# A change to a kernel

A Trainium2 kernel in raw Bass. Each change is traced through the code before it is run; then its result is given, and at the end why.

## The inputs

From the reference program:

~~~python
D_MODEL = 1024
BATCH = 1
SEQ = 512
DEPTH = 2
CTX_LEN = 256
GRID_W = 64
N_MIXERS = 2
N_HEADS = 8
HEAD_DIM = 64
V_DIM = 2 * HEAD_DIM
QK_WIDTH = N_HEADS * 2 * HEAD_DIM
V_WIDTH = N_HEADS * V_DIM
ROPE_THETA = 10000.0
ROPE_PAIRS = HEAD_DIM // 4
N_FOURIER_GROUPS = 4
FOURIER_GROUP = D_MODEL // N_FOURIER_GROUPS
D_FF = 2816
N_MOD = 9
Q_BLOCK = 128
EPS = 1e-6
N_ATTN_LAYERS = (DEPTH + N_MIXERS - 1) // N_MIXERS
N_FOURIER_LAYERS = DEPTH // N_MIXERS
DEPTH_2 = 1
NSA_HEADS = 8
NSA_KV_HEADS = 2
NSA_GROUP = NSA_HEADS // NSA_KV_HEADS
SWA_HEADS = 8
SWA_KV_HEADS = 2
SWA_GROUP = SWA_HEADS // SWA_KV_HEADS
NSA_WIDTH = NSA_HEADS * HEAD_DIM
SWA_WIDTH = SWA_HEADS * HEAD_DIM
NSA_KV_WIDTH = NSA_KV_HEADS * HEAD_DIM
SWA_KV_WIDTH = SWA_KV_HEADS * HEAD_DIM
CMP_LEN = 32
CMP_STRIDE = 16
CMP_HIDDEN = 256
SLC_LEN = 64
SLC_TOPK = 8
NSA_WINDOW = 256
SLC_QUERY_CHUNK = 64
SWA_WINDOW = 128
BAND_BLOCK = 128
N_GROUPS = 4
EXPERTS_PER_GROUP = 8
EXPERT_TOPK = 2
EXPERT_FF = 256
def setup_inputs(seed=0):
    out = dict(first_inputs(seed))
    for name, value in second_inputs(seed + 1).items():
        if name != "x":
            out[name + "_2"] = value
    return out
def setup_inputs(seed=0):
    import zlib
    import numpy as np
    out = dict(_drawn_inputs(seed))
    spreads = {}
    factors = {'attn_q_g': 4.855,
     'attn_k_g': 4.042,
     'attn_lam_q1': 3.201,
     'attn_lam_k1': 3.914,
     'attn_lam_q2': 3.43,
     'attn_lam_k2': 5.482,
     'norm_mix_g_2': 4.053,
     'cmp_pos_k_2': 6.729,
     'b_group_2': 27.456,
     'b_expert_2': 20.81,
     'norm_final_g_2': 8.048,
     'cmp_pos_v_2': 5.382,
     'sinks_2': 8.0,
     'norm_ffn_g_2': 5.878}
    for name, (base, spread) in spreads.items():
        noise = np.random.default_rng([zlib.crc32(name.encode()), seed]).standard_normal(out[name].shape)
        drawn = base * np.exp(spread * noise) if base else spread * noise
        out[name] = jnp.asarray(drawn.astype(out[name].dtype))
    for name, factor in factors.items():
        out[name] = (out[name] * factor).astype(out[name].dtype)
    return out
~~~

## The kernel

This version passes the check below. Parts that the changes do not touch are left out, as marked.

~~~python
from contextlib import ExitStack
import numpy as np
import concourse.bass as bass
from concourse import mybir
F32 = mybir.dt.float32
F32R = mybir.dt.float32r
ALU = mybir.AluOpType
ACT = mybir.ActivationFunctionType
AX_X = mybir.AxisListType.X
ds = bass.ds
P = 128
D = 1024
KD = D // P
NX = 512
NY = 256
NT = NX + NY
FF = 2816
KF = FF // P
NMOD = 9
EPS = 1e-6
CMP_LEN, CMP_STRIDE, CMP_HIDDEN = 32, 16, 256
CMP_BLOCKS = NX // CMP_STRIDE - CMP_LEN // CMP_STRIDE + 1
NSA_WINDOW, SWA_WINDOW = 256, 128
EXPERTS, GROUPS = 32, 4
CAP = 64
EXTRAS = 2 * NX // CAP
MOE_BLOCKS = EXPERTS + EXTRAS
PAIRS = MOE_BLOCKS // 2
NO_ROW = 32768
GU_SLOTS, DN_SLOTS = 4, 7
HEADS = 8
HD = 64
KT = NT // P
LAMBDA_INIT = 0.2
SLOTS = 3
SLOT = 2 * KD * P
FF_PARTS = ((6, 6, 6, 4), (12, 10))
class Count:
    def __init__(self, ctx, nc, name):
        self.sem = ctx.enter_context(nc.semaphore(name))
        self.at = 0
class Ring:
    def __init__(self, ctx, nc):
        self.buf = ctx.enter_context(nc.sbuf_tensor("weights", [P, SLOTS, SLOT], F32))
        self.landed = [ctx.enter_context(nc.semaphore(f"slab_landed{s}")) for s in range(SLOTS)]
        self.used = [ctx.enter_context(nc.semaphore(f"slab_used{s}")) for s in range(SLOTS)]
        self.n = [0] * SLOTS
    def view(self, s, *dims):
        size = int(np.prod(dims))
        names = "abcd"[:len(dims)]
        flat = self.buf[:, s, 0:size]
        if len(dims) == 1:
# ... lines 53 to 63 stand in the diff
        build(nc, io, ctx)
def build(nc, io, ctx):
    def sb(name, shape, at=ctx, dtype=F32):
        return at.enter_context(nc.sbuf_tensor(name, shape, dtype))
    def count(name):
        return Count(ctx, nc, name)
    ring = Ring(ctx, nc)
    ps = ctx.enter_context(nc.psum_tensor("ps", [P, 8, 512], F32))
    xy = sb("xy", [P, KD, NT])
    ones = sb("ones", [P, P])
    eps = sb("eps", [P, 1])
    mods = [sb(f"mods{i}", [P, NMOD * KD, 2 - i]) for i in range(2)]
    mod_gain = [sb(f"mod_gain{i}", [P, 3, KD, 2 - i]) for i in range(2)]
    bmod = sb("bmod", [P, NMOD * KD, 2])
    normg = sb("normg", [P, 3 * KD, 2])
    mod_sum = sb("mod_sum", [P, 2, 3, 2])
    tmp = sb("tmp", [P, 2, NT])
    rstd = tmp[:, 1, :]
    bones = sb("bones", [P, P])
    ident = sb("ident", [P, P])
    rot = sb("rot", [P, 3, P])
    qkg = sb("qkg", [P, 2])
    lamt = sb("lamt", [P, 8])
    subg = sb("subg", [P, 2])
    stat = sb("stat", [P, 2, 8])
    gains2 = sb("gains2", [P, 3, KD, 1])
    dist = tmp[:].rearrange("p a n -> p (a n)")[:, 0:1152]
    dist_c = sb("dist_c", [P, 4, CMP_BLOCKS])
    slopes = sb("slopes", [P, 16])
    sinks = sb("sinks", [P, 8])
    gates = sb("gates", [P, HEADS, 3, 4])
    stat2 = sb("stat2", [P, 2, 4, 16])
    kc_sb = sb("kc", [P, CMP_BLOCKS])
    vc_sb = sb("vc", [CMP_BLOCKS, 2, HD])
    slot_rows = ctx.enter_context(nc.sbuf_tensor("slot_rows", [P, 2, PAIRS], mybir.dt.uint32))
    extra_rows = ctx.enter_context(nc.sbuf_tensor("extra_rows", [P, EXTRAS], mybir.dt.uint32))
    share = sb("share", [P, 2, NX // P])
    def gate_up_slot(j):
        a = (2, 3, 1, 0)[j % GU_SLOTS]
        return big[:, a * 4 * D:(a + 1) * 4 * D]
    def down_slot(j):
        a = j % DN_SLOTS
        if a == 0:
            return rope[:].rearrange("p a n -> p (a n)")
        return ring.buf[:, a - 1, :] if a < 4 else hbuf[:, (a - 4) * 2 * D:(a - 3) * 2 * D]
    def load_expert(sync, j, gate_up=True, down=True):
        e = ORDER[j]
        if gate_up:
            sync.dma_start(gate_up_slot(j), io["w_exp_gu"][e]).then_inc(gu_landed[j % GU_SLOTS].sem, 16)
        if down:
            sync.dma_start(down_slot(j), io["w_exp_dn"][e]).then_inc(dn_landed[j % DN_SLOTS].sem, 16)
    def xin(n):
        return work[:, 8 * D:9 * D] if n % 2 == 0 else tmp[:].rearrange("p a n -> p (a n)")[:, 0:D]
    hbuf = h = big = work = rope = mod_w = cond_row = None
    def stage_buffers(tag, which=("big", "work"), own=None):
        nonlocal hbuf, h, big, work, rope, mod_w, cond_row
        own = ExitStack() if own is None else own
        if "big" in which:
            big = sb("big" + tag, [P, 16 * D], own)
            rope = sb("rope" + tag, [P, 4, NX], own)
        if "work" not in which:
            return own
        hbuf = sb("hbuf" + tag, [P, KD * NT], own)
        h = hbuf[:].rearrange("p (k n) -> p k n", k=KD)
        work = sb("work" + tag, [P, 12 * NT], own)
        mod_w = [work[:, b * 3 * D:(b + 1) * 3 * D].rearrange("p (a k) -> p a k", a=3) for b in range(2)]
        cond_row = work[:, 6 * D:8 * D].rearrange("p (c k) -> p c k", c=2)
        return own
    loaded = count("inputs_loaded")
    tables = count("tables_landed")
    proj_done = [count(f"head_product{s}") for s in range(2)]
    raw_done = [count(f"head_copied{s}") for s in range(2)]
    hss_done = [count(f"head_square_sums{s}") for s in range(2)]
    hroot = [count(f"head_roots{s}") for s in range(2)]
    t1_done = [count(f"rope_cos_part{s}") for s in range(2)]
    head_done = [count(f"head_normalised{s}") for s in range(2)]
    staged = [count(f"head_staged{s}") for s in range(2)]
    score_done = [count(f"scores{s}") for s in range(2)]
    max_done = [count(f"score_max{s}") for s in range(2)]
    exp_done = [count(f"exponentials{s}") for s in range(2)]
    prob_done = [count(f"probabilities{s}") for s in range(2)]
    turn_done = [count(f"turned{s}") for s in range(2)]
    turn_ev = [count(f"turned_copied{s}") for s in range(2)]
    pv_done = [count(f"values_product{s}") for s in range(2)]
    o_done = [count(f"output_copied{s}") for s in range(2)]
    const_set = count("constants_set")
    silu_done = count("condition_silu")
    mod_landed = [count(f"mod_weights_landed{b}") for b in range(2)]
    mod_summed = count("mod_sums")
    mod_used = [count(f"mod_stored{b}") for b in range(2)]
    small_landed = count("mod_tables_landed")
    dve_chain = count("vector_step")
    sq_done = count("squares")
    ss_done = count("square_sums")
    root_done = count("roots")
    rstd_done = count("inverse_roots")
    scaled = count("scaled")
    shifted = count("shifted")
    silu_g = [count(f"gate_silu{s}") for s in range(2)]
    act_done = [count(f"hidden{s}") for s in range(2)]
    down_done = [count(f"down_product{s}") for s in range(2)]
    added = [count(f"residual_added{s}") for s in range(2)]
    out_done = count("out_stored")
    high_done = [count(f"weights_high_part{s}") for s in range(2)]
    slab_done = [count(f"slab_product{s}") for s in range(2)]
    hidden_high = [count(f"hidden_high_part{s}") for s in range(2)]
    hidden_low = [count(f"hidden_low_part{s}") for s in range(2)]
    in_high = count("input_high_part")
    in_low = count("input_low_part")
    room_act = count("hidden_room_found")
    counted = count("assignments_counted")
    rows_cleared = count("row_buffers_cleared")
    rows_stored = count("token_rows_stored")
# ... lines 177 to 184 stand in the diff
    hidden_mm = count("expert_gate_and_up_products")
    gate_done = count("expert_gate_silu")
    hidden_done = count("expert_hidden")
    hidden_turned = count("expert_hidden_turned")
    hidden_copied = count("expert_hidden_copied")
    y_mm = count("expert_down_products")
    y_by_act = count("pair_result_copied_by_scalar")
    y_by_vec = count("pair_result_copied_by_vector")
    y_stored = [count(f"pair_result_stored{b}") for b in range(2)]
    y_read = [count(f"results_read{i}") for i in range(NX // P)]
    room = count("staging_room_found")
    def step(ins):
        ins.then_inc(dve_chain.sem, 1)
        dve_chain.at += 1
    def steps_done(eng):
        eng.wait_ge(dve_chain.sem, dve_chain.at)
    def prefetch(sync, first, used):
        for s, src in first:
            sync.wait_ge(ring.used[s], used[s])
            sync.dma_start(ring.buf[:, s, 0:src.shape[1]], src).then_inc(ring.landed[s], 16)
    def first_gu(name, i):
        return [(s, io[name + "_gu"][i, s]) for s in range(2)]
    def open_counts(eng, counts):
        for c in counts:
            eng.sem_inc(c.sem, 1)
            c.at = 1
    mod_product = ps[:, 6:8, :].rearrange("p b n -> p (b n)")
    def load_mod(sync, i, b, tile, n):
        sync.dma_start(mod_w[b][:, 0:n], io["w_mod"][i, ds(tile, n)].rearrange("a p k -> p a k"))\
            .then_inc(mod_landed[b].sem, 16)
    def sum_mod(vector, i, b, tile, n, landed, sums):
        conds = 2 - i
        vector.wait_ge(mod_landed[b].sem, landed)
        for j in range(n):
            for c in range(conds):
                last = c == conds - 1
                if not last:
                    vector.wait_ge(mod_summed.sem, sums - n * conds + j * conds)
                vector.tensor_tensor_reduce(mod_w[b][:, j, :] if last else mod_product, mod_w[b][:, j, :],
                                            cond_row[:, c, :], 1.0, 0.0, ALU.mult, ALU.add,
                                            mod_sum[:, b, j, c:c + 1]).then_inc(mod_summed.sem, 1)
        vector.wait_ge(mod_summed.sem, sums)
        at = ds(tile, n)
        vector.tensor_tensor(mods[i][:, at, :], mod_sum[:, b, 0:n, 0:conds], bmod[:, at, 0:conds], ALU.add)\
            .then_inc(mod_used[b].sem, 1)
    def gains_of_mods(vector, i, norms, gates):
        for b in range(2):
            vector.wait_ge(mod_used[b].sem, mod_used[b].at)
        for j in norms:
            a = (3 * j + 1) * KD
            step(vector.scalar_tensor_tensor(mod_gain[i][:, j], mods[i][:, a:a + KD, :], 1.0,
                                             normg[:, j * KD:(j + 1) * KD, 0:2 - i], ALU.add, ALU.mult))
        halve(vector, i, gates)
    def halve(vector, i, gates):
        for j in gates:
            g = mods[i][:, j * KD:(j + 1) * KD, :]
            step(vector.tensor_scalar(g, g, 0.5, None, ALU.mult))
        steps_done(vector)
    MOD_TURN = ((3, 2), (3, 3))
    MOD_BEFORE = [NMOD * KD - KF // 2 * sum(n) for n in MOD_TURN]
    def mod_groups(i):
        return [(g % 2, 3 * g, min(3, MOD_BEFORE[i] - 3 * g)) for g in range(-(-MOD_BEFORE[i] // 3))]
    def sum_first_mods(vector, i):
        for b, tile, n in mod_groups(i):
            mod_landed[b].at += 16
            mod_summed.at += n * (2 - i)
            sum_mod(vector, i, b, tile, n, mod_landed[b].at, mod_summed.at)
            mod_used[b].at += 1
    def start(nxt):
        with nc.Block() as block:
            @block.sync
            def _(sync):
                sync.dma_start(cond_row, io["cond"]).then_inc(loaded.sem, 16)
                groups = mod_groups(0)
                for g, (b, tile, n) in enumerate(groups):
                    if g >= 2:
                        sync.wait_ge(mod_used[b].sem, g // 2)
                    load_mod(sync, 0, b, tile, n)
                    if g == 1:
                        sync.dma_start(bmod[:], io["b_mod"][0]).then_inc(small_landed.sem, 16)
# ... lines 265 to 342 left out
    def split_ahead(eng, phases, split, item, before=None):
# ... lines 344 to 358 left out
    def feed_forward(name, i, cols, gain, shift, gate, nxt, mod=None):
# ... lines 360 to 373 left out
        for c, tiles in enumerate(cuts):
            phases.append(("gate_up", tiles // 2, n, first // 2, tiles, io[name + "_gu"], first, (0, SLOT)))
            n += tiles // 2
            phases.append(("down", dturns, n, c * dturns, tiles, io[name + "_d"], 0, (first * P, (first + tiles) * P)))
# ... lines 378 to 380 left out
        n0 = list(ring.n)
# ... lines 382 to 628 left out
    def attention_tables(block):
# ... lines 630 to 637 left out
        def _(vector):
# ... lines 639 to 653 left out
            lam_at.append(lam_sum)
# ... lines 655 to 661 left out
    def head_inputs(block, which, dst, nxt):
# ... lines 663 to 665 left out
        n0 = list(ring.n)
# ... lines 667 to 772 left out
    def values(block, V, nxt):
        turns, C = 2, 2 * P
        n0 = list(ring.n)
# ... lines 776 to 1008 left out
    def project_residual(block, w, src, gate, nxt, ready, experts_ahead=False):
        turns = 2
        n0 = list(ring.n)
# ... lines 1012 to 1118 left out
    def mixer_inputs(gain, F, G, full, split_h, split_w):
# ... lines 1120 to 1125 left out
        n0 = list(ring.n)
# ... lines 1127 to 1357 left out
    def branches(block, F, V2, kcT, vc, Oa, Ob):
# ... lines 1359 to 1397 left out
        def _(pe):
# ... lines 1399 to 1426 left out
            def weigh(t, b, q):
# ... lines 1428 to 1433 left out
                for br in (1, 2, 3):
                    n = width(br, q) // P
                    for a in range(n):
                        jobs.append((7 if br == 3 else 6,
# ... lines 1438 to 1606 left out
    def merge(block, Oab, G, U, nxt, ready):
        turns = 2
        w = io["w_ab"]
        n0 = list(ring.n)
# ... lines 1611 to 1659 left out
    def router_tables():
        o, tabs = 4 * D, []
        for name in ROUTER:
            n = int(np.prod(io[name].shape[1:]))
            dst = work[:, o:o + n]
            tabs.append((dst.rearrange("p (k n) -> p k n", k=KD) if name == "w_route" else dst, io[name], tables))
            o += n
        return tabs
    def route():
        TT = NX // P
        NE, NG, PER = EXPERTS, GROUPS, EXPERTS // GROUPS
# ... lines 1671 to 1673 left out
        wr, rb, rev, base, slot_no, before, slot_table = (dst for dst, _, _ in router_tables())
        o = [4 * D + sum(int(np.prod(dst.shape[1:])) for dst, _, _ in router_tables())]
        slot_in_pair, pair_first = slot_table[:, 0:P], slot_table[:, P:P + PAIRS + 1]
        row_ids = slot_table[:, P + PAIRS + 1:P + PAIRS + 1 + 4 * TT].rearrange("p (a c) -> p a c", a=2)
        partition = slot_table[:, P + PAIRS + 1 + 4 * TT:P + PAIRS + 2 + 4 * TT]
# ... lines 1679 to 1694 left out
        reached = part(NA * (PAIRS + 1)).rearrange("p (c n) -> p c n", c=NA)
        in_pair = part(NA * PAIRS).rearrange("p (c n) -> p c n", c=NA)
        pair_no, place = part(NA), part(NA)
        placed = part(NA * P).rearrange("p (c n) -> p c n", c=NA)
        ids = part(NA * 2 * PAIRS).rearrange("p (c n) -> p c n", c=NA)
        rowsf = part(2 * PAIRS)
# ... lines 1701 to 1707 left out
        with nc.Block() as block:
            @block.sync
            def _(sync):
# ... lines 1711 to 1713 left out
                for j in range(4, DN_SLOTS):
                    if ORDER[j] < EXPERTS:
                        load_expert(sync, j, gate_up=False)
            @block.vector
            def _(vector):
# ... lines 1719 to 1735 left out
                mark.append(dve_chain.at)
# ... lines 1737 to 1752 left out
                mark.append(dve_chain.at)
                each(lambda i: vector.tensor_tensor(v[:, i, 7:8], v[:, i, 5:6], v[:, i, 3:4], ALU.subtract))
                mark.append(dve_chain.at)
# ... lines 1756 to 1762 left out
                mark.append(dve_chain.at)
                vector.wait_ge(counted.sem, c0 + 2)
                step(vector.tensor_tensor(past[0:NE], slot_no[0:NE, 0:EXTRAS], ps[0:NE, 1, 2 * P:2 * P + EXTRAS], ALU.is_ge))
                mark.append(dve_chain.at)
# ... lines 1767 to 1781 left out
                step(vector.tensor_tensor(reached, slot.unsqueeze(2).to_broadcast([P, NA, PAIRS + 1]),
                                          pair_first.unsqueeze(1).to_broadcast([P, NA, PAIRS + 1]), ALU.is_ge))
                steps_done(vector)
                step(vector.reduce_sum(pair_no, reached[:, :, 1:PAIRS + 1], AX_X))
                step(vector.tensor_tensor(in_pair, reached[:, :, 0:PAIRS], reached[:, :, 1:PAIRS + 1], ALU.subtract))
                steps_done(vector)
                step(vector.scalar_tensor_tensor(place, pair_no, -float(P), slot, ALU.mult, ALU.add))
                for a in range(2):
                    step(vector.tensor_tensor(ids[:, :, a * PAIRS:(a + 1) * PAIRS], in_pair,
                                              row_ids[:, a, :].unsqueeze(2).to_broadcast([P, NA, PAIRS]), ALU.mult))
# ... lines 1792 to 1794 left out
                mark.append(dve_chain.at)
# ... lines 1796 to 1800 left out
                step(vector.tensor_scalar(rowsf, ps[:, 4, 0:2 * PAIRS], float(NO_ROW), None, ALU.add))
                steps_done(vector)
                step(vector.tensor_copy(slot_rows[:].rearrange("p a n -> p (a n)"), rowsf))
                mark.append(dve_chain.at)
# ... lines 1805 to 1821 left out
            def _(pe):
# ... lines 1823 to 1837 left out
                        pe.matmul(nearer[:, i, :], before if j == i else ones[:], hot[:, j, :],
                                  start=(j == 0), stop=(j == i))
                for i in range(TT):
                    mm = pe.matmul(ps[0:NE, 1, P:2 * P], hot[:, i, :], ones[:], start=(i == 0), stop=(i == TT - 1))
                mm.then_inc(counted.sem, 1)
                pe.wait_ge(dve_chain.sem, mark[3])
                pe.matmul(ps[0:NE, 1, 2 * P:3 * P], before[0:NE, 0:NE], extra[0:NE], start=True, stop=False)
                pe.matmul(ps[0:NE, 1, 2 * P:3 * P], ident[0:NE, 0:NE], extra[0:NE], start=False, stop=True)
                pe.matmul(ps[:, 1, 3 * P:3 * P + NE], extra[0:NE], before[0:NE, 0:NE], start=True, stop=True)\
                    .then_inc(counted.sem, 1)
                pe.wait_ge(dve_chain.sem, mark[4])
                pe.matmul(ps[:, 0, 0:EXTRAS], ones[0:NE, :], past[0:NE], start=True, stop=True)\
                    .then_inc(counted.sem, 1)
                pe.wait_ge(turn_ev[0].sem, v0 + TT)
                pe.wait_ge(dve_chain.sem, mark[5])
                for c in range(NA):
                    mm = pe.matmul(ps[:, 4, 0:2 * PAIRS], placed[:, c, :], ids[:, c, :], start=(c == 0), stop=(c == NA - 1))
                mm.then_inc(counted.sem, 1)
            @block.gpsimd
            def _(gpsimd):
                for b in range(2):
                    gpsimd.memset(xin(b), 0.0).then_inc(rows_cleared.sem, 1)
                gpsimd.wait_ge(rows_cleared.sem, 2)
                gpsimd.wait_ge(rows_stored.sem, 16 * TT)
                gpsimd.wait_ge(dve_chain.sem, mark[6])
                for n in range(2):
                    gather_rows(gpsimd, n)
        tables.at += 16 * len(ROUTER)
        proj_done[0].at += TT
        exp_done[0].at += 2 * TT
        turn_done[0].at += TT
        turn_ev[0].at += TT
        counted.at += 4
    def gather_rows(gpsimd, n):
        gpsimd.indirect_dma_start(xin(n), None, io["token_rows"],
                                  bass.IndirectOffsetOnAxis(slot_rows[:, 0, SEQ[n]:SEQ[n] + 1], 0),
                                  bounds_check=NX - 1, oob_is_err=False).then_inc(x_landed[n % 2].sem, 16)
    def experts():
        NP = PAIRS
        HF = D // 2
        gT = work[:, 0:D].rearrange("p (k n) -> p k n", k=KD)
        y = [work[:, (1 + b) * D:(2 + b) * D] for b in range(2)]
        gate = [work[:, 3 * D + b * 2 * P:3 * D + (b + 1) * 2 * P] for b in range(2)]
        hidden = [work[:, 3 * D + (2 + b) * 2 * P:3 * D + (3 + b) * 2 * P] for b in range(2)]
        act = [work[:, 4 * D + b * 2 * P:4 * D + (b + 1) * 2 * P].rearrange("p (f n) -> p f n", f=2) for b in range(2)]
        rows_ps = ps[:, 0:2, :].rearrange("p b n -> p (b n)")
        turned_ps = ps[:, 4, 0:2 * P]
        y_ps = ps[:, 5:7, :].rearrange("p b n -> p (b n)")
        def in_order(turn, gate_up, hidden_turn, down):
            turn(0)
            for n in range(NP):
                gate_up(n)
                if n + 1 < NP:
                    turn(n + 1)
                hidden_turn(n)
                down(n)
        with nc.Block() as block:
            @block.sync
            def _(sync):
                for j in range(4, MOE_BLOCKS):
                    e = ORDER[j]
                    if e >= EXPERTS:
                        continue
                    sync.wait_ge(hidden_mm.sem, (j - GU_SLOTS) // 2 + 1)
                    load_expert(sync, j, down=False)
                    if j >= DN_SLOTS:
                        sync.wait_ge(y_mm.sem, (j - DN_SLOTS) // 2 * 2 + 2)
                        load_expert(sync, j, gate_up=False)
            @block.gpsimd
            def _(gpsimd):
                def scatter_rows(n):
                    for c in (y_by_act, y_by_vec):
                        gpsimd.wait_ge(c.sem, n + 1)
                    gpsimd.indirect_dma_start(io["pair_rows"], bass.IndirectOffsetOnAxis(slot_rows[:, 1, SEQ[n]:SEQ[n] + 1], 0),
                                              y[n % 2], None, bounds_check=2 * NX - 1, oob_is_err=False)\
                        .then_inc(y_stored[n % 2].sem, 16)
                def load_extras(n):
                    for j in (2 * n, 2 * n + 1):
                        c = ORDER[j] - EXPERTS
                        gpsimd.wait_ge(hidden_mm.sem, (j - GU_SLOTS) // 2 + 1)
# ... lines 1918 to 1930 stand in the diff
                        gather_rows(gpsimd, n + 2)
                    if n > 0:
                        scatter_rows(n - 1)
                    if n + 2 < NP and SEQ[n + 2] >= EXPERTS // 2:
                        load_extras(n + 2)
                scatter_rows(NP - 1)
            @block.tensor
# ... lines 1938 to 1944 stand in the diff
                def turn(n):
                    pe.wait_ge(x_landed[n % 2].sem, 16 * (n // 2 + 1))
                    if n > 0:
                        for c in (rows_by_act, rows_by_vec):
                            pe.wait_ge(c.sem, n)
                    for k in range(KD):
                        mm = pe.transpose(rows_ps[:, k * P:(k + 1) * P], xin(n)[:, k * P:(k + 1) * P], ident[:])
                    mm.then_inc(rows_turned.sem, 1)
                def gate_up(n):
                    weights_landed(2 * n, GU_SLOTS, gu_landed, extra_gu_landed)
                    weights_landed(2 * n + 1, GU_SLOTS, gu_landed, extra_gu_landed)
                    for c in (rows_by_act, rows_by_vec):
                        pe.wait_ge(c.sem, n + 1)
                    if n >= 2:
                        pe.wait_ge(hidden_done.sem, n - 1)
                    for k in range(KD):
                        for b in range(2):
                            w = gate_up_slot(2 * n + b).rearrange("p (k n) -> p k n", k=KD)
                            mm = pe.matmul(ps[b * CAP:(b + 1) * CAP, 2 + n % 2, :], gT[:, k, b * CAP:(b + 1) * CAP],
                                           w[:, k, :], start=(k == 0), stop=(k == KD - 1))
                    mm.then_inc(hidden_mm.sem, 1)
                def hidden_turn(n):
                    pe.wait_ge(hidden_done.sem, n + 1)
                    if n > 0:
                        pe.wait_ge(hidden_copied.sem, n)
                    for f in range(2):
                        mm = pe.transpose(turned_ps[:, f * P:(f + 1) * P], hidden[n % 2][:, f * P:(f + 1) * P], ident[:])
                    mm.then_inc(hidden_turned.sem, 1)
                def down(n):
                    weights_landed(2 * n, DN_SLOTS, dn_landed, extra_dn_landed)
                    weights_landed(2 * n + 1, DN_SLOTS, dn_landed, extra_dn_landed)
                    pe.wait_ge(hidden_copied.sem, n + 1)
                    if n > 0:
                        for c in (y_by_act, y_by_vec):
                            pe.wait_ge(c.sem, n)
                    for a in range(2):
                        for f in range(2):
                            for b in range(2):
                                w = down_slot(2 * n + b).rearrange("p (f n) -> p f n", f=2)
                                mm = pe.matmul(y_ps[b * CAP:(b + 1) * CAP, a * HF:(a + 1) * HF],
                                               act[n % 2][:, f, b * CAP:(b + 1) * CAP], w[:, f, a * HF:(a + 1) * HF],
                                               start=(f == 0), stop=(f == 1))
                        mm.then_inc(y_mm.sem, 1)
                in_order(turn, gate_up, hidden_turn, down)
            @block.scalar
            def _(scalar):
                def turn(n):
                    scalar.wait_ge(rows_turned.sem, n + 1)
                    if n > 0:
                        scalar.wait_ge(hidden_mm.sem, n)
                    scalar.activation(gT[:, 0:KD // 2, :].rearrange("p k n -> p (k n)"), rows_ps[:, 0:HF], ACT.Copy)\
                        .then_inc(rows_by_act.sem, 1)
                def gate_up(n):
                    scalar.wait_ge(hidden_mm.sem, n + 1)
                    if n >= 2:
                        scalar.wait_ge(hidden_done.sem, n - 1)
                    scalar.activation(gate[n % 2], ps[:, 2 + n % 2, 0:2 * P], ACT.Silu).then_inc(gate_done.sem, 1)
                def hidden_turn(n):
                    pass
                def down(n):
                    scalar.wait_ge(y_mm.sem, 2 * n + 1)
                    if n >= 2:
                        scalar.wait_ge(y_stored[n % 2].sem, 16 * (n // 2))
                    scalar.activation(y[n % 2][:, 0:HF], y_ps[:, 0:HF], ACT.Copy).then_inc(y_by_act.sem, 1)
                in_order(turn, gate_up, hidden_turn, down)
            @block.vector
            def _(vector):
                def turn(n):
                    vector.wait_ge(rows_turned.sem, n + 1)
                    if n > 0:
                        vector.wait_ge(hidden_mm.sem, n)
                    vector.tensor_copy(gT[:, KD // 2:KD, :].rearrange("p k n -> p (k n)"), rows_ps[:, HF:D])\
                        .then_inc(rows_by_vec.sem, 1)
                def gate_up(n):
                    vector.wait_ge(gate_done.sem, n + 1)
                    if n >= 2:
                        vector.wait_ge(hidden_turned.sem, n - 1)
                    vector.tensor_tensor(hidden[n % 2], gate[n % 2], ps[:, 2 + n % 2, 2 * P:4 * P], ALU.mult)\
                        .then_inc(hidden_done.sem, 1)
                def hidden_turn(n):
# ... lines 2025 to 2034 left out
    def combine():
# ... lines 2036 to 2040 left out
        with nc.Block() as block:
            @block.sync
            def _(sync):
                for b in range(2):
                    sync.wait_ge(y_stored[b].sem, 16 * (PAIRS // 2))
# ... lines 2046 to 2151 left out
def layouts(a):
# ... lines 2153 to 2217 left out
    L["b_route"] = np.broadcast_to(np.concatenate([a["b_group_2"][0], a["b_expert_2"][0]]), (P, GROUPS + EXPERTS))
    L["rev"] = np.broadcast_to(np.arange(EXPERTS, 0, -1, dtype=np.float32), (P, EXPERTS))
    gu = np.concatenate([a["w_gate_e_2"][0], a["w_up_e_2"][0]], axis=2)
    L["w_exp_gu"] = gu.reshape(EXPERTS, KD, P, 4 * P).transpose(0, 2, 1, 3).reshape(EXPERTS, P, 4 * KD * P)
    L["w_exp_dn"] = a["w_down_e_2"][0].reshape(EXPERTS, 2, P, D).transpose(0, 2, 1, 3).reshape(EXPERTS, P, 2 * D)
    L["expert_base"] = np.broadcast_to(CAP * np.arange(EXPERTS, dtype=np.float32), (P, EXPERTS))
    token = np.arange(P)[:, None] + P * np.arange(NX // P)[None, :]
    ids = np.concatenate([token, token, token, token + NX], axis=1) - NO_ROW
    L["slot_table"] = np.concatenate([np.broadcast_to(np.arange(P), (P, P)),
                                      np.broadcast_to(P * np.arange(PAIRS + 1), (P, PAIRS + 1)),
# ... lines 2228 to 2257 left out
~~~

## The check

Each version is built for the chip and then run in the instruction-level simulator with its race detector on. The run must end, and the outputs must be finite and agree with the reference within bounds. A version can fail by a data race, a semaphore race, a deadlock, NaN or inf, wrong values, a read of memory that it has not written, or a refusal by the build. The simulator fills memory that was never written with NaN and refuses most reads of bytes that still belong to an earlier tile.

## Change 1, to the kernel above

~~~diff
--- before.py
+++ after.py
@@ -53,11 +53,7 @@
             return flat
         return flat.rearrange(f"p ({' '.join(names)}) -> p {' '.join(names)}",
                               **{a: n for a, n in zip(names, dims)})
-SEQ = []
-for n in range(EXPERTS // 2):
-    SEQ.append(n)
-    if n % 2 and n < EXPERTS // 2:
-        SEQ.append(EXPERTS // 2 + n // 2)
+SEQ = list(range(PAIRS))
 ORDER = [2 * n + b for n in SEQ for b in range(2)]
 def program(nc, io):
     with ExitStack() as ctx:
@@ -177,8 +173,8 @@
     x_landed = [count(f"pair_rows_landed{b}") for b in range(2)]
     gu_landed = [count(f"gate_up_weights_landed{b}") for b in range(GU_SLOTS)]
     dn_landed = [count(f"down_weights_landed{b}") for b in range(DN_SLOTS)]
-    extra_gu_landed = [count(f"extra_gate_up_weights_landed{b}") for b in range(2)]
-    extra_dn_landed = [count(f"extra_down_weights_landed{b}") for b in range(2)]
+    extra_gu_landed = [count(f"extra_gate_up_weights_landed{b}") for b in range(4)]
+    extra_dn_landed = [count(f"extra_down_weights_landed{b}") for b in range(4)]
     rows_turned = count("pair_rows_turned")
     rows_by_act = count("pair_rows_copied_by_scalar")
     rows_by_vec = count("pair_rows_copied_by_vector")
@@ -1918,13 +1914,13 @@
                         gpsimd.indirect_dma_start(gate_up_slot(j), None, io["w_exp_gu"].rearrange("e p n -> (e p) n"),
                                                   bass.IndirectOffsetOnAxis(extra_rows[:, c:c + 1], 0),
                                                   bounds_check=EXPERTS * P - 1, oob_is_err=False)\
-                            .then_inc(extra_gu_landed[j % 2].sem, 16)
+                            .then_inc(extra_gu_landed[c % 4].sem, 16)
                         if j >= DN_SLOTS:
                             gpsimd.wait_ge(y_mm.sem, (j - DN_SLOTS) // 2 * 2 + 2)
                         gpsimd.indirect_dma_start(down_slot(j), None, io["w_exp_dn"].rearrange("e p n -> (e p) n"),
                                                   bass.IndirectOffsetOnAxis(extra_rows[:, c:c + 1], 0),
                                                   bounds_check=EXPERTS * P - 1, oob_is_err=False)\
-                            .then_inc(extra_dn_landed[j % 2].sem, 16)
+                            .then_inc(extra_dn_landed[c % 4].sem, 16)
                 for n in range(NP):
                     if n + 2 < NP:
                         gpsimd.wait_ge(rows_turned.sem, n + 1)
@@ -1938,7 +1934,7 @@
             def _(pe):
                 def weights_landed(j, slots, landed, extra_landed):
                     if ORDER[j] >= EXPERTS:
-                        pe.wait_ge(extra_landed[j % 2].sem, 16 * ((ORDER[j] - EXPERTS) // 2 + 1))
+                        pe.wait_ge(extra_landed[ORDER[j] % 4].sem, 16 * ((ORDER[j] - EXPERTS) // 4 + 1))
                     else:
                         uses = sum(ORDER[i] < EXPERTS for i in range(j % slots, j + 1, slots))
                         pe.wait_ge(landed[j % slots].sem, 16 * uses)
~~~

### Trace

1. The diff, in order.
 - `SEQ` becomes `list(range(PAIRS))`. With EXTRAS = 2*512/64 = 16, MOE_BLOCKS = 48 and PAIRS = 24, `ORDER` becomes 0..47. It touches every `ORDER[j]` and `SEQ[n]` index, and so the loads in `route` and `experts`.
 - `extra_gu_landed` and `extra_dn_landed` grow from two to four semaphores each.
 - `load_extras` increments index `c % 4` in place of `j % 2`, for gate-up and for down.
 - `weights_landed` waits on `ORDER[j] % 4` at `16 * ((ORDER[j] - EXPERTS) // 4 + 1)`.

2. Does the new order still cover everything? The old list was 0, 1, 16, 2, 3, 17, ..., 14, 15, 23, which is 24 entries. The new list holds the same 24 entries once each. `slot_rows[:, 0, SEQ[n]:SEQ[n] + 1]` and the scatter use the same `SEQ[n]`, so rows return to their own pair. The order is consistent.

3. Early loads in `route`: `for j in range(4, DN_SLOTS): if ORDER[j] < EXPERTS` formerly took only j = 6, as ORDER[4], ORDER[5] were 32, 33. It now takes j = 4, 5, 6. `down_slot` puts j = 4 in hbuf[0:2D], j = 5 in hbuf[2D:4D] and j = 6 in hbuf[4D:6D]. Could hbuf[0:4D] still be read there? The three lines before this loop are left out, as are the reads of h. If h keeps its stride of 768, columns 4096 to 6143 hold the tail of k = 5 and all of k = 6, 7. A gate good for j = 6 must then follow the reads of the last k. No printed line shows a fault here, and this stays a small doubt.

4. Do the regular counts agree? In `experts`, sync loads gate-up for j = 4..31 and down for j = 7..31. `uses` for j = 4 in gate-up is 2: the load of j = 0 and this one. For down j = 4 it is 1, supplied by `route`. For j = 31, gate-up slot 3 waits 8*16 = 128 and down slot 3 (31 % 7) waits 5*16 = 80, for j = 3, 10, 17, 24, 31. All match. The sources of j = 0..3 are unchanged, as ORDER[0..3] was 0..3 before.

5. Slot reuse at the switch to extras. `load_extras(16)` runs in gpsimd's n = 14. For j = 32, gate-up slot 0 was last used by j = 28 in pair 14, and the wait is `hidden_mm` >= (28)//2+1 = 15, which is pair 14's product. Down slot 4 was used by j = 25 in pair 12, and the wait is `y_mm` >= 25//2*2+2 = 26, the end of down(12). For j = 33 the down wait is 28, the end of down(13), and j = 26 sits in pair 13. For j = 47, the gate-up wait is 22 (pair 21) and the down wait is 42 (pair 20, j = 40). No weight bytes are overwritten early.

6. Is there a deadlock? In gpsimd's n = 16 the waits are `rows_turned` >= 17, y copies >= 16, `hidden_mm` >= 17 and `y_mm` up to 32. PE reaches them by turn(16), down(15), gate_up(16). These need the gather of pair 16 and the gate-up loads of pair 16, both issued at n = 14. turn(17) needs the gather issued at n = 15. At n = 21 the last extras load for pair 23 after gate_up(21), whose weights were issued at n = 19. No cycle closes.

7. Do the extra indices and values agree? For c = 0..15, `ORDER[j] % 4` = (32+c) % 4 = c % 4. The wait is 16*(c//4+1): 16 for c = 0, 32 for c = 4, 64 for c = 12. Each semaphore gets four increments, in that order of issue. The arithmetic is right.

8. Can an increment for c+4 be in flight while c's wait is still open? First gate-up. c = 0 is j = 32 (pair 16) and c = 4 is j = 36 (pair 18). The second load waits `hidden_mm` >= (36-4)//2+1 = 17, so gate_up(16) has finished, and it had waited for c = 0's gate-up semaphore to reach 16. The next increment comes after that wait. Gate-up is closed by this `hidden_mm` wait.

9. The same question for down. The load of j = 36 increments `extra_dn_landed[0]`, the semaphore of j = 32. The wait that consumes j = 32 is in PE's down(16), at value 16. Before issuing j = 36, gpsimd at n = 16 has passed `scatter_rows(15)`, which proves down(15); `hidden_mm` >= 17, which proves gate_up(16); and `y_mm` >= (36-7)//2*2+2 = 30, which proves down(14). None of them proves down(16). For j = 37 the `y_mm` wait is 32, which is down(15), and its partner j = 33 is also consumed in down(16).

10. Does some other wait show that j = 32's or j = 33's down data has landed? Gpsimd issued at n = 14: gate-up 32, down 32, gate-up 33, down 33. gate_up(16) waits for the two gate-up loads only. At gate_up(16) no DMA of that queue later than down 33 has been waited for: the gather of pair 17 is consumed by turn(17), after gate_up(16), and gate-up 34 by gate_up(17). The Trainium skill's DMA page says completion order does not follow from sharing a queue, and that two DMAs in flight on one semaphore can jointly reach 16 from different engines before the first has wholly landed. If no other wait shows that down 33 has landed, PE's wait for 16 in down(16) could be met partly by increments of j = 37 while j = 33 is incomplete. The suspicion is not cleared by these.

11. Was that gap covered before? Extra pairs stood three turns apart, with first extras at turn 2 and then turn 5. The load for turn 5 was issued at n = 3, after `scatter_rows(2)`, whose y copies prove down(2). Down(2) had waited for the earlier down load, so two semaphores sufficed. With adjacent extra pairs and four semaphores the reuse distance is two turns, and `scatter_rows(m - 1)` stops one pair short. The seven down slots let the load run ahead of the semaphore's last wait.

12. How often does it arise? Pairs 18 to 23 each reuse semaphores of the pair two before, so it occurs for c = 4..15. The slots differ (j = 33 uses 33 % 7 = 5, j = 37 uses 2), so the writes do not collide. A weak wait would also expose a read of slot 5 to an unfinished write, but the root would be the shared semaphore.

13. The indirect loads use the same operands and bounds as before, and the four semaphores added are a small growth. Outputs in `y_stored` still count 12 per parity. The forecast is a semaphore race on `extra_dn_landed`, with doubt left because both increments come from one gpsimd queue and a checker may take these as ordered. The unseen gate in `route` is a lesser risk.

Verdict before the run: it fails with a semaphore race (chance of passing: 27 in 100).

### Result

The version passed the check. It also gave the right result on a Trainium2 chip.

## Why change 1 passed

A near version failed with a semaphore race:

~~~text
SemaphoreRace: PE (I-15507) waits for semaphore $189 extra_gate_up_weights_landed0 >= 16, which can be met by Pool (I-14511) (incremented it to 16) and also by Pool (I-14536) (incremented it to 32): on hardware the wait may pass after either.
~~~

From that version to this one:

~~~diff
--- before.py
+++ after.py
@@ -174,6 +174,6 @@
     gu_landed = [count(f"gate_up_weights_landed{b}") for b in range(GU_SLOTS)]
     dn_landed = [count(f"down_weights_landed{b}") for b in range(DN_SLOTS)]
-    extra_gu_landed = [count(f"extra_gate_up_weights_landed{b}") for b in range(2)]
-    extra_dn_landed = [count(f"extra_down_weights_landed{b}") for b in range(2)]
+    extra_gu_landed = [count(f"extra_gate_up_weights_landed{b}") for b in range(4)]
+    extra_dn_landed = [count(f"extra_down_weights_landed{b}") for b in range(4)]
     rows_turned = count("pair_rows_turned")
     rows_by_act = count("pair_rows_copied_by_scalar")
@@ -1915,5 +1915,5 @@
                                                   bass.IndirectOffsetOnAxis(extra_rows[:, c:c + 1], 0),
                                                   bounds_check=EXPERTS * P - 1, oob_is_err=False)\
-                            .then_inc(extra_gu_landed[j % 2].sem, 16)
+                            .then_inc(extra_gu_landed[c % 4].sem, 16)
                         if j >= DN_SLOTS:
                             gpsimd.wait_ge(y_mm.sem, (j - DN_SLOTS) // 2 * 2 + 2)
@@ -1921,5 +1921,5 @@
                                                   bass.IndirectOffsetOnAxis(extra_rows[:, c:c + 1], 0),
                                                   bounds_check=EXPERTS * P - 1, oob_is_err=False)\
-                            .then_inc(extra_dn_landed[j % 2].sem, 16)
+                            .then_inc(extra_dn_landed[c % 4].sem, 16)
                 for n in range(NP):
                     if n + 2 < NP:
@@ -1935,5 +1935,5 @@
                 def weights_landed(j, slots, landed, extra_landed):
                     if ORDER[j] >= EXPERTS:
-                        pe.wait_ge(extra_landed[j % 2].sem, 16 * ((ORDER[j] - EXPERTS) // 2 + 1))
+                        pe.wait_ge(extra_landed[ORDER[j] % 4].sem, 16 * ((ORDER[j] - EXPERTS) // 4 + 1))
                     else:
                         uses = sum(ORDER[i] < EXPERTS for i in range(j % slots, j + 1, slots))
~~~

The easiest place to break is a wait on an extras semaphore that a later load can also meet.

In the near version c = 0 and c = 2 (pairs 16 and 17) share `extra_gu_landed[0]`. In the order of issue in `load_extras` these are the first two increments of that semaphore, the message's 16 and 32. The load for j = 34 waits only for `hidden_mm` >= (34-4)//2+1 = 16, which is gate_up(15). The wait for 16 stands in gate_up(16). That the wait "may pass after either" is the message's rule; the DMA page gives the ground, as two DMAs in flight can jointly fill one count.

With `c % 4` the next user is c = 4, j = 36. It waits for `hidden_mm` >= 17, so gate_up(16) has already used its wait. Every gate-up pair closes this way.

The down side is less direct. j = 36 and 37 are issued after gate_up(16), not after down(16). For j = 32 the DMA page helps: on SWDGE all 16 engines post, each increment landing after that engine's earlier writes. The landed gate-up load of j = 33, issued after down load 32, therefore covers it. For j = 33 against 37 the wait in turn(17) does the same: it stands before down(16) and takes the gather of pair 17, issued after down load 33. The checker did not report that pair. The one correct chip run shows no failure, but does not prove an order.

The trace in hindsight. Step 13 went wrong: it forecast "a semaphore race on `extra_dn_landed`" from steps 9 and 10, which looked for a covering wait no further than gate_up(16). The wait is not missing for j = 33 against 37: turn(17) waits for the gather of pair 17 before down(16). The printed code settles that: `in_order` puts turn(n + 1) before down(n).

Step 10 singled out j = 33 but never closed the question for j = 32, and step 12 then counted both. The order of the calls in `load_extras` puts down 32 before gate-up 33, and gate_up(16) waits for the latter. By the DMA page's strongly ordered increments, down 32 has then landed. That clears the even blocks, and for the odd ones turn(n + 1) waits before down(n) for a gather issued after their loads, so nothing of step 12's "c = 4..15" remains.

Step 8 was right and holds the main reason for the pass. The counts in steps 4, 5 and 7 recount correctly. Step 3's doubt about the early hbuf loads was left open; the run reported nothing there.

To carry over. When loads that share a rotating semaphore move closer together, check for each reuse that the new load's own waits prove the previous count was consumed, or that the increments it counted had all landed, or that the waiting engine has already passed a wait that shows them landed. Do this separately for each semaphore family, and keep a missing proof apart from a certain checker report.
